# Rescheduling the kernel's opening: load order of activations and first modulation rows, rotary-angle arithmetic spread over the Vector queue, later Sin activations, and one weight split moved to GpSimd

A Trainium2 kernel in raw Bass, reviewed for correctness before it was run.

## The reference

~~~python
import jax, jax.numpy as jnp
from jax import lax
import numpy as np
D_MODEL = 1024
BATCH = 1
SEQ = 1024
DEPTH = 2
CHUNK = 64
N_MIXERS = 3
HEAD_DIM = 64
ROPE_THETA = 10000.0
NORM_EPS = 1e-6
SWA_HEADS = D_MODEL // HEAD_DIM
SWA_KV_HEADS = SWA_HEADS // 8
SWA_GROUP = SWA_HEADS // SWA_KV_HEADS
SWA_WINDOW = 128
SWA_WINDOW_CHUNKS = SWA_WINDOW // CHUNK
SWA_KEYS = SWA_WINDOW_CHUNKS * CHUNK
SWA_Q_WIDTH = SWA_HEADS * HEAD_DIM
SWA_KV_WIDTH = SWA_KV_HEADS * HEAD_DIM
GMLP_BLOCK = 128
GMLP_WIDTH = 2 * D_MODEL
GMLP_GROUPS = 8
GMLP_GROUP_WIDTH = GMLP_WIDTH // GMLP_GROUPS
SB_HEADS = D_MODEL // HEAD_DIM
SB_BLOCK = 128
MLP_HIDDEN = 4 * D_MODEL
N_SWA_LAYERS = (DEPTH + N_MIXERS - 1) // N_MIXERS
N_GMLP_LAYERS = (DEPTH + N_MIXERS - 2) // N_MIXERS
N_SB_LAYERS = (DEPTH + N_MIXERS - 3) // N_MIXERS
MAX_POS_OFFSET = 4096
kernel_name = 'hybrid_chunk_causal_swa_gmlp_stickbreaking_trunk'
def rms_norm(x, gain):
    xf = x.astype(jnp.float32)
    y = xf * lax.rsqrt(jnp.mean(xf * xf, axis=-1, keepdims=True) + NORM_EPS)
    return (y * gain.astype(jnp.float32)).astype(x.dtype)
def layer_norm(x, gain):
    xf = x.astype(jnp.float32)
    mu = jnp.mean(xf, axis=-1, keepdims=True)
    var = jnp.mean(jnp.square(xf - mu), axis=-1, keepdims=True)
    return ((xf - mu) * lax.rsqrt(var + NORM_EPS) * gain.astype(jnp.float32)).astype(x.dtype)
def rope(x, positions):
    d = x.shape[-1]
    inv_freq = ROPE_THETA ** (-jnp.arange(0, d, 2, dtype=jnp.float32) / d)
    ang = positions.astype(jnp.float32)[..., None] * inv_freq
    cos = jnp.cos(ang)[:, :, None, :]
    sin = jnp.sin(ang)[:, :, None, :]
    xf = x.astype(jnp.float32)
    x1, x2 = jnp.split(xf, 2, axis=-1)
    out = jnp.concatenate([x1 * cos - x2 * sin, x2 * cos + x1 * sin], axis=-1)
    return out.astype(x.dtype)
def swa_sink_attention(h, positions, w_qkv, q_gain, k_gain, sinks, w_o):
    B, S, _ = h.shape
    n_chunks = S // CHUNK
    q, k, v = jnp.split(h @ w_qkv, [SWA_Q_WIDTH, SWA_Q_WIDTH + SWA_KV_WIDTH], axis=-1)
    q = q.reshape(B, S, SWA_HEADS, HEAD_DIM)
    k = k.reshape(B, S, SWA_KV_HEADS, HEAD_DIM)
    v = v.reshape(B, S, SWA_KV_HEADS, HEAD_DIM)
    q = rope(rms_norm(q, q_gain), positions)
    k = rope(rms_norm(k, k_gain), positions)
    q = q.reshape(B, n_chunks, CHUNK, SWA_KV_HEADS, SWA_GROUP, HEAD_DIM)
    k = k.reshape(B, n_chunks, CHUNK, SWA_KV_HEADS, HEAD_DIM)
    v = v.reshape(B, n_chunks, CHUNK, SWA_KV_HEADS, HEAD_DIM)
    def shift(t, lag):
        if lag == 0:
            return t
        return jnp.pad(t, ((0, 0), (lag, 0), (0, 0), (0, 0), (0, 0)))[:, :n_chunks]
    lags = range(SWA_WINDOW_CHUNKS - 1, -1, -1)
    kk = jnp.concatenate([shift(k, j) for j in lags], axis=2)
    vv = jnp.concatenate([shift(v, j) for j in lags], axis=2)
    key_lag = (SWA_WINDOW_CHUNKS - 1) - jnp.arange(SWA_KEYS) // CHUNK
    valid = (jnp.arange(n_chunks)[:, None] - key_lag[None, :]) >= 0
    scores = jnp.einsum('bnqhgd,bnkhd->bnhgqk', q, kk).astype(jnp.float32) * (HEAD_DIM ** -0.5)
    scores = jnp.where(valid[None, :, None, None, None, :], scores, -jnp.inf)
    sink = sinks.astype(jnp.float32).reshape(SWA_KV_HEADS, SWA_GROUP)[None, None, :, :, None, None]
    m = jnp.maximum(jnp.max(scores, axis=-1, keepdims=True), sink)
    p = jnp.exp(scores - m)
    probs = p / (jnp.sum(p, axis=-1, keepdims=True) + jnp.exp(sink - m))
    o = jnp.einsum('bnhgqk,bnkhd->bnqhgd', probs.astype(vv.dtype), vv)
    return o.reshape(B, S, SWA_Q_WIDTH) @ w_o
def gmlp_spatial_gating(h, w_uv, v_gain, w_s, s_bias, w_o):
    B, S, _ = h.shape
    n_blocks = S // GMLP_BLOCK
    uv = jax.nn.gelu(h @ w_uv, approximate=False)
    u, v = jnp.split(uv, 2, axis=-1)
    v = layer_norm(v, v_gain)
    v = v.reshape(B, n_blocks, GMLP_BLOCK, GMLP_GROUPS, GMLP_GROUP_WIDTH)
    chunk_of = jnp.arange(GMLP_BLOCK) // CHUNK
    mask = chunk_of[None, :] <= chunk_of[:, None]
    w = jnp.where(mask[None], w_s, 0).astype(v.dtype)
    s = jnp.einsum('gij,bnjgc->bnigc', w, v) + s_bias.T[None, None, :, :, None].astype(v.dtype)
    return (u * s.reshape(B, S, GMLP_WIDTH)) @ w_o
def stick_breaking_attention(h, w_qkv, w_o):
    B, S, _ = h.shape
    q, k, v = jnp.split(h @ w_qkv, 3, axis=-1)
    q = q.reshape(B, S, SB_HEADS, HEAD_DIM)
    k = k.reshape(B, S, SB_HEADS, HEAD_DIM)
    v = v.reshape(B, S, SB_HEADS, HEAD_DIM)
    outs = []
    for n in range(S // SB_BLOCK):
        q0 = n * SB_BLOCK
        kl = q0 + SB_BLOCK
        z = jnp.einsum('bqhd,bkhd->bhqk', q[:, q0:kl], k[:, :kl]).astype(jnp.float32) * (HEAD_DIM ** -0.5)
        t_q = q0 + jnp.arange(SB_BLOCK)
        t_k = jnp.arange(kl)
        causal = t_k[None, :] < t_q[:, None]
        log_keep = jnp.where(causal, -jax.nn.softplus(z), 0.0)
        later = lax.cumsum(log_keep, axis=3, reverse=True) - log_keep
        a = jnp.where(causal, jnp.exp(jax.nn.log_sigmoid(z) + later), 0.0)
        outs.append(jnp.einsum('bhqk,bkhd->bqhd', a.astype(v.dtype), v[:, :kl]))
    o = jnp.concatenate(outs, axis=1).reshape(B, S, SB_HEADS * HEAD_DIM)
    return o @ w_o
def squared_relu_mlp(h, w1, w2):
    return jnp.square(jax.nn.relu(h @ w1)) @ w2
def setup_inputs(seed: int = 0) -> dict:
    key = jax.random.key(seed)
    ks = jax.random.split(key, 24)
    nrm = jax.random.normal
    f32 = jnp.float32
    D = D_MODEL
    x = nrm(ks[0], (BATCH, SEQ, D), f32)
    c = nrm(ks[1], (BATCH, D), f32)
    offsets = jax.random.randint(ks[2], (BATCH, 1), 0, MAX_POS_OFFSET, dtype=jnp.int32)
    positions = offsets + jnp.arange(SEQ, dtype=jnp.int32)[None, :]
    norm1_gain = 1.0 + 0.02 * nrm(ks[3], (DEPTH, D), f32)
    norm2_gain = 1.0 + 0.02 * nrm(ks[4], (DEPTH, D), f32)
    mod_w = nrm(ks[5], (DEPTH, D, 6 * D), f32) * (0.5 * D ** -0.5)
    mod_b = 0.02 * nrm(ks[6], (DEPTH, 6 * D), f32)
    swa_w_qkv = nrm(ks[7], (N_SWA_LAYERS, D, SWA_Q_WIDTH + 2 * SWA_KV_WIDTH), f32) * D ** -0.5
    swa_q_gain = 1.0 + 0.02 * nrm(ks[8], (N_SWA_LAYERS, HEAD_DIM), f32)
    swa_k_gain = 1.0 + 0.02 * nrm(ks[9], (N_SWA_LAYERS, HEAD_DIM), f32)
    swa_sinks = 0.5 * nrm(ks[10], (N_SWA_LAYERS, SWA_HEADS), f32)
    swa_w_o = nrm(ks[11], (N_SWA_LAYERS, SWA_Q_WIDTH, D), f32) * SWA_Q_WIDTH ** -0.5
    gmlp_w_uv = nrm(ks[12], (N_GMLP_LAYERS, D, 2 * GMLP_WIDTH), f32) * D ** -0.5
    gmlp_v_gain = 1.0 + 0.02 * nrm(ks[13], (N_GMLP_LAYERS, GMLP_WIDTH), f32)
    gmlp_w_s = nrm(ks[14], (N_GMLP_LAYERS, GMLP_GROUPS, GMLP_BLOCK, GMLP_BLOCK), f32) * GMLP_BLOCK ** -0.5
    gmlp_s_bias = 1.0 + 0.1 * nrm(ks[15], (N_GMLP_LAYERS, GMLP_GROUPS, GMLP_BLOCK), f32)
    gmlp_w_o = nrm(ks[16], (N_GMLP_LAYERS, GMLP_WIDTH, D), f32) * GMLP_WIDTH ** -0.5
    sb_w_qkv = nrm(ks[17], (N_SB_LAYERS, D, 3 * SB_HEADS * HEAD_DIM), f32) * D ** -0.5
    sb_w_o = nrm(ks[18], (N_SB_LAYERS, SB_HEADS * HEAD_DIM, D), f32) * (SB_HEADS * HEAD_DIM) ** -0.5
    mlp_w1 = nrm(ks[19], (DEPTH, D, MLP_HIDDEN), f32) * D ** -0.5
    mlp_w2 = nrm(ks[20], (DEPTH, MLP_HIDDEN, D), f32) * MLP_HIDDEN ** -0.5
    return {'x': x, 'c': c, 'positions': positions,
            'norm1_gain': norm1_gain, 'norm2_gain': norm2_gain, 'mod_w': mod_w, 'mod_b': mod_b,
            'swa_w_qkv': swa_w_qkv, 'swa_q_gain': swa_q_gain, 'swa_k_gain': swa_k_gain,
            'swa_sinks': swa_sinks, 'swa_w_o': swa_w_o,
            'gmlp_w_uv': gmlp_w_uv, 'gmlp_v_gain': gmlp_v_gain, 'gmlp_w_s': gmlp_w_s,
            'gmlp_s_bias': gmlp_s_bias, 'gmlp_w_o': gmlp_w_o,
            'sb_w_qkv': sb_w_qkv, 'sb_w_o': sb_w_o,
            'mlp_w1': mlp_w1, 'mlp_w2': mlp_w2}
def reference(x, c, positions, norm1_gain, norm2_gain, mod_w, mod_b,
              swa_w_qkv, swa_q_gain, swa_k_gain, swa_sinks, swa_w_o,
              gmlp_w_uv, gmlp_v_gain, gmlp_w_s, gmlp_s_bias, gmlp_w_o,
              sb_w_qkv, sb_w_o, mlp_w1, mlp_w2):
    cond = jax.nn.silu(c)
    for i in range(DEPTH):
        mod = (cond @ mod_w[i] + mod_b[i])[:, None, :]
        shift1, scale1, gate1, shift2, scale2, gate2 = jnp.split(mod, 6, axis=-1)
        h = rms_norm(x, norm1_gain[i]) * (1 + scale1) + shift1
        kind, slot = i % N_MIXERS, i // N_MIXERS
        if kind == 0:
            y = swa_sink_attention(h, positions, swa_w_qkv[slot], swa_q_gain[slot],
                                   swa_k_gain[slot], swa_sinks[slot], swa_w_o[slot])
        elif kind == 1:
            y = gmlp_spatial_gating(h, gmlp_w_uv[slot], gmlp_v_gain[slot], gmlp_w_s[slot],
                                    gmlp_s_bias[slot], gmlp_w_o[slot])
        else:
            y = stick_breaking_attention(h, sb_w_qkv[slot], sb_w_o[slot])
        x = x + gate1 * y
        h = rms_norm(x, norm2_gain[i]) * (1 + scale2) + shift2
        x = x + gate2 * squared_relu_mlp(h, mlp_w1[i], mlp_w2[i])
    return x
_drawn_inputs = setup_inputs
def setup_inputs(seed=0):
    import zlib
    import numpy as np
    out = dict(_drawn_inputs(seed))
    spreads = {}
    factors = {'norm1_gain': 8.0,
     'norm2_gain': 4.695,
     'swa_q_gain': 8.0,
     'swa_k_gain': 8.0,
     'swa_sinks': 8.0,
     'gmlp_v_gain': 8.0,
     'gmlp_s_bias': 2.919}
    for name, (base, spread) in spreads.items():
        noise = np.random.default_rng([zlib.crc32(name.encode()), seed]).standard_normal(out[name].shape)
        drawn = base * np.exp(spread * noise) if base else spread * noise
        out[name] = __import__('jax').numpy.asarray(drawn.astype(out[name].dtype))
    for name, factor in factors.items():
        out[name] = (out[name] * factor).astype(out[name].dtype)
    return out
~~~

## The kernel before

This version passed the check below.

Parts that the change does not touch are left out, as marked.

~~~python
import concourse.bass as bass
from concourse import mybir
from contextlib import ExitStack
D = 1024
S = 1024
P = 128
KC = D // P
HALF = 512
HEADS, KV, HD = 16, 2, 64
GROUP = HEADS // KV
CHUNK = 64
NCH = S // CHUNK
PAD = CHUNK
HIDDEN = 4 * D
MLP_GROUPS = HIDDEN // D
GWIDTH = 2 * D
VCH = GWIDTH // P
EPS = 1e-6
MAGIC = 12582912.0
TWO_PI_1 = 6.28125
TWO_PI_2 = 0.0019350051879882812
TWO_PI_3 = 3.019915981956753e-07
PI = 3.1415925
TWO_PI = 6.283185307179586
LAG = 3
ROWS_BY_TENSOR = 1
U_K, U_Q, U_V = 0, 1, KC + 1
Q_ORDER = (0, 2, 1, 3)
STEPS = 2 * NCH
QSLOTS = 6
U_WO = KC + 2
PLAIN_PAIRS = 2
MLP_UNITS = 2 * PLAIN_PAIRS + KC
U_FAST = [U_WO + 2 * KC + (MLP_UNITS + KC) * layer for layer in range(3)]
W_FIRST = U_FAST[0] - KC
W_GV = W_FIRST + 2 * KC * MLP_GROUPS
W_GU = W_GV + VCH
W_SECOND = W_GU + 4 * KC
PRODUCTS = 7
DOWN_PAIRS = KC // 2
BANK = (0, 1, 0, 1, 0, 2, 0)
FRESH = (0, 1, 5)
WRITES = ((0, 0), (1, 1), (0, 1), (0, 1), (1, 1), (0, 0), (1, 0))
AFTER = {3: 3, 4: 2, 5: 1}
U_SECOND = U_WO + KC
SCALED = ((0, 1), (2, 3), (4,), (5, 6), (7,), (8, 9), (), ())
LATE_ROWS = ((0, 0, 1, 2, 1, 2, 2), (0, 0, 1, 0, 1, 1, 2, 1, 2))
LATE_ORDER = (0, 1, 2, 3, 4, 5, 6, 7, 14, 15, 8, 9, 10, 11, 12, 13)
HIGHS = tuple(tuple(k for k in ks if k < KC) for ks in SCALED)
O_B11, O_T1, O_T2, O_B22, O_T3, O_B21, O_T4, O_B12 = range(8)
BLOCKS = (O_B12, O_B22, O_B11, O_B21)
OUTPUTS = 7
QUADS = 4
POOL_LOWS = 3
UP_PAIRS = MLP_GROUPS * QUADS
FAST_UP = UP_PAIRS - PLAIN_PAIRS
DOWN_GROUPS = (MLP_GROUPS - 1, 1, MLP_GROUPS)
FIRST_OUT = (0, VCH // 2, 0)
OUT_BLOCKS = 4
ALL_PAIRS = tuple(FAST_UP + g * DOWN_PAIRS for g in DOWN_GROUPS)
A11, A12, A21, A22 = range(4)
S_1, S_2, S_4, S_3 = range(4)
SUM_OF = {S_3: 1, S_1: 2, S_2: 3, S_4: 4}
COUPLE_SUM = {S_1: 0, S_2: 2, S_4: 4, S_3: 6}
COUPLE_PLACE = {S_1: 0, S_2: 2, S_4: 0, S_3: 2}
ROWS_AT = (3, 4, 6, 7, 9, 10, 12, 13)
V_FAST = VCH // 2 - PLAIN_PAIRS
V_ROWS = ((0, 1, 1, 0, 2, 2, 2), (1, 2, 1, 2, 2, 0, 0), (0, 1, 1, 1, 2, 2, 2),
          (1, 1, 1, 2, 2, 0, 0), (0, 1, 1, 1, 2, 2, 2), (1, 1, 1, 2, 2, 0, 0))
COLUMNS_AFTER = ((1, 6), (3, 6), (5, 6))
GATE_ROWS = (9, 11, 13, 14, 15, 16, 18, 20)
TURNS_AFTER = ((0, 5), (0, 6), (1, 1), (1, 2))
BLENDS = ((4, 5, 7, 8), (3, 4, 6, 7)) + 6 * ((2, 3, 5, 6),)
GATED = (0, 1, 2, 4, 3, 5, 7, 6)
GO_ORDER = (0, 2, 4, 6, 1, 3, 5, 7)
CLOSE = {O_B11: 0, O_B21: 1, O_B12: 2, O_B22: 3}
BEFORE = {2: 0, 3: 1, 4: 2, 6: 4}
PLACED = ((0, 0, 0), (1, 0, 0), (1, 4, 1), (0, 4, 1), (1, 0, 1), (0, 4, 0), (1, 4, 0))
PREPARED = {1: 1, 2: 2, 4: 3, 6: 4}
SHIFT1, SCALE1, GATE1, SHIFT2, SCALE2, GATE2 = range(6)
PARTS = 12
def build(nc, x_in, c_in, pos_in, weights, mod_w, cols, mats, ws_in, bias_in, q_dram, v_dram, out):
    f32, f32r, i32 = mybir.dt.float32, mybir.dt.float32r, mybir.dt.int32
    ALU = mybir.AluOpType
    ACT = mybir.ActivationFunctionType
    X = mybir.AxisListType.X
    ctx = ExitStack()
    with ctx:
        def sb(name, shape, dt=f32, where=ctx):
            return where.enter_context(nc.sbuf_tensor(name, shape, dt))
        def sem(name):
            return ctx.enter_context(nc.semaphore(name))
# ... lines 93 to 142 left out
        hid_dram = [nc.dram_tensor(f"hid_dram{i}", (UP_PAIRS, OUTPUTS + 1, P, HALF), f32, kind="Internal").ap() for i in range(3)]
        pp = [ctx.enter_context(nc.psum_tensor(f"pp{i}", [P, S], f32)) for i in range(4)]
# ... lines 145 to 153 left out
        sel_q = colt[:, sink0 + 8:sink0 + 12]
        sel_k = colt[:, sink0 + 12:sink0 + 14]
        raw_in = [sem("raw_in0"), sem("raw_in1")]
        hi_done, lo_done = sem("hi_done"), sem("lo_done")
        gemm = sem("gemm")
        evac = [sem("evac0"), sem("evac1")]
        c_ld, const_in = sem("c_ld"), sem("const_in")
        x_ld = [sem(f"x_ld{i}") for i in range(4)]
        mf_in = [sem(f"mf_in{i}") for i in range(2 * KC)]
        pos_s, pos_f, pos_b = sem("pos_s"), sem("pos_f"), sem("pos_b")
        first_used, row_cols, inv_done = sem("first_used"), sem("row_cols"), sem("inv_done")
        dv = sem("dv")
        cexp, angle, trig = sem("cexp"), sem("angle"), sem("trig")
        mt_in = [sem("mt_in0"), sem("mt_in1")]
        mt_used = sem("mt_used")
        mf_used = sem("mf_used")
        mod_mm, mod_done = sem("mod_mm"), sem("mod_done")
        sq_done, ss_done = sem("sq_done"), sem("ss_done")
        ss_mm, sd_done, rs_done = sem("ss_mm"), sem("sd_done"), sem("rs_done")
# ... lines 173 to 207 left out
        RING_MLP, RING_GV = 2 * KC, 4 * KC
# ... lines 209 to 425 left out
        fast = [Layer(layer) for layer in range(3)]
        block = ctx.enter_context(nc.Block())
        @block.sync
        def _(sp):
            sp.dma_start(cond[:, 0, :], c_in).then_inc(c_ld, 16)
            sp.dma_start(colt[:, :], cols).then_inc(const_in, 16)
            sp.dma_start(ones[:, :], mats[:, 1, :]).then_inc(const_in, 16)
            sp.dma_start(ident[:, :], mats[:, 0, :]).then_inc(const_in, 16)
            sp.dma_start(qa[0:1, 0, :].bitcast(i32), pos_in[0:1, :]).then_inc(pos_s, 16)
            for i in range(4):
                sp.dma_start(x[:, 2 * i:2 * i + 2, :], x_in[:, 2 * i:2 * i + 2, :]).then_inc(x_ld[i], 16)
            for q in range(2 * KC):
                sp.dma_start(mod_first[:, q, :], mod_w[(q + KC) % (2 * KC)]).then_inc(mf_in[q], 16)
            for s in range(2):
                sp.dma_start(w_raw[:, s, :, :], weights[(KC, 0)[s]]).then_inc(raw_in[s], 16)
            def load_block(pair, s, skip=0):
                sp.wait_ge(lo_done, pair * 2 + (s - 1))
                sp.dma_start(w_raw[:, s, :, :], weights[pair * 2 + (s + skip)]).then_inc(raw_in[s], 16)
            def load_blocks(first, last, skip):
                with sp.Fori(first, last) as pair:
                    for s in range(2):
                        load_block(pair, s, skip)
            def load_fast(L):
# ... lines 449 to 513 left out
                for pair in range(PLAIN_PAIRS):
                    for s in range(2):
                        sp.wait_ge(lo_done, 2 * (L.first + pair) + s - 1)
                        sp.dma_start(w_raw[:, s, :, :], weights[L.up_row(pair, s)]).then_inc(raw_in[s], 16)
                sp.wait_ge(lo_done, 2 * (L.first + PLAIN_PAIRS) - 1)
                load_quad(0, A11)
                load_quad(0, A12)
                sp.wait_ge(lo_done, 2 * (L.first + PLAIN_PAIRS))
                load_quad(0, A21)
                load_quad(0, A22)
# ... lines 524 to 619 left out
        def _(pool):
            def split_lo(pair, s):
                pool.wait_ge(hi_done, pair * 2 + (s + 1))
                nc.gpsimd.tensor_tensor(out=w_lo[:, s, :, :], in0=w_raw[:, s, :, :],
                                        in1=w_hi[:, s, :, :].bitcast(f32), op=ALU.subtract).then_inc(lo_done, 1)
            nc.gpsimd.memset(kf[:, 0:PAD], 0.0).then_inc(pads, 1)
            nc.gpsimd.memset(vt[:, 0:PAD], 0.0).then_inc(v_pad, 1)
            pool.wait_ge(pads, 1)
            pool.wait_ge(v_pad, 1)
            with pool.Fori(1, U_WO // 2) as pair:
                for s in range(2):
                    split_lo(pair, s)
            split_lo(U_WO // 2, 0)
            def normalise(t, b):
                pool.wait_ge(p_sum, t + 1)
                nc.gpsimd.tensor_tensor(out=pr[:, b, :, 0:P], in0=pr[:, b, :, 0:P],
                                        in1=small[:, b, 3, :].unsqueeze(2).to_broadcast([P, 4, P]),
                                        op=ALU.mult).then_inc(p_norm, 1)
            with pool.Fori(0, NCH // 2) as m:
                for b in range(4):
                    normalise(m * 4 + b, b)
            split_lo(U_WO // 2, 1)
            def fast_weights(L):
# ... lines 643 to 685 left out
                def weight_low(n, t):
                    pool.wait_ge(w_high, L.products_done(n, t))
                    nc.gpsimd.tensor_tensor(out=L.weight_quad(w_lo, n, t), in0=L.weight_source(n, t),
                                            in1=L.weight_quad(w_hi, n, t).bitcast(f32), op=ALU.subtract).then_inc(w_low_p, 1)
                def second_low(part):
                    ks = slice(QUADS * part, QUADS * part + QUADS)
                    return nc.gpsimd.tensor_tensor(out=w_lo[:, 0, ks, :], in0=w_raw[:, 0, ks, :],
                                                   in1=w_hi[:, 0, ks, :].bitcast(f32), op=ALU.subtract)
                pool.wait_ge(half_high, L.layer + 1)
                second_low(0).then_inc(half_low, 1)
                pool.wait_ge(hi_done, 2 * L.first + 3)
                second_low(1).then_inc(lo_done, 1)
                split_lo(L.first + 1, 1)
                for r in (S_3, S_1, S_2):
# ... lines 700 to 746 left out
            def split_units(first, last):
                pool.wait_ge(lo_done, first * 2)
                with pool.Fori(first, last) as pair:
                    for s in range(2):
                        split_lo(pair, s)
            split_units(U_WO // 2 + 1, U_SECOND // 2 + 1)
            for L in fast:
                pool.wait_ge(lo_done, 2 * L.first + 2)
                fast_weights(L)
                if L.closes:
                    split_units(L.first + PLAIN_PAIRS, L.first + PLAIN_PAIRS + DOWN_PAIRS + 1)
        @block.scalar
        def _(act):
            def split_hi(pair, s):
                act.wait_ge(raw_in[s], pair * 16 + 16)
                if not static(pair) or pair:
                    act.wait_ge(gemm, pair * 2 + (s - 1))
                nc.scalar.activation(w_hi[:, s, :, :], w_raw[:, s, :, :], ACT.Copy).then_inc(hi_done, 1)
            def load_mod(q, slot, tile=None):
                if not static(q) or q >= 2:
                    act.wait_ge(mt_used, q - 1)
                late = 0 if static(q) and q < RING_MLP else 2 * KC
                act.dma_start((mod_t if tile is None else tile)[:, slot, :], mod_w[q + (2 * KC + late)]).then_inc(mt_in[slot], 16)
            def square(k, s):
                nc.scalar.activation(tmp[:, s, :], x[:, bass.ds(k, 1), :].rearrange("p a s -> p (a s)"),
                                     ACT.Square).then_inc(sq_done, 1)
            def deviations(n, half):
                act.wait_ge(ss_mm, 2 * n + half + 1)
                nc.scalar.activation(root[:, 4 * half:4 * half + 4], pp[2][:, HALF * half:HALF * half + 4], ACT.Sqrt,
                                     bias=eps, scale=1.0 / D).then_inc(sd_done, 1)
            def norm(n):
                act.wait_ge(mod_done, 3 * n + 2)
# ... lines 779 to 808 left out
                with act.Fori(0, KC // 2) as i:
                    for s in range(2):
                        high(i * 2 + s, s, 1)
            act.wait_ge(c_ld, 16)
            nc.scalar.activation(cond[:, 1, :], cond[:, 0, :], ACT.Exp, scale=-1.0).then_inc(cexp, 1)
            for k in range(KC):
                if k % 2 == 0:
                    act.wait_ge(x_ld[k // 2], 16)
                nc.scalar.activation(square_tile(k), x[:, k, :], ACT.Square).then_inc(sq_done, 1)
            act.wait_ge(angle, 1)
            nc.scalar.activation(cos[:, :], cos[:, :], ACT.Sin).then_inc(trig, 1)
            nc.scalar.activation(sin[:, :], sin[:, :], ACT.Sin).then_inc(trig, 1)
            act.wait_ge(const_in, 48)
            nc.scalar.activation(root[:, 0:1], eps, ACT.Sqrt)
            act.wait_ge(ss_done, KC)
            for half in range(2):
                nc.scalar.activation(tmp[0:1, 1, columns_of(half)], pp[0][0:1, columns_of(half)], ACT.Sqrt,
                                     bias=eps[0:1, :], scale=1.0 / D).then_inc(sd_done, 1)
            for half in range(2):
                act.wait_ge(inv_done, half + 1)
                nc.scalar.activation(mod_t[:, 0, columns_of(half)].rearrange("p (b m) -> p b m", m=P),
                                     inv[:, 4 * half:4 * half + 4].unsqueeze(2).to_broadcast([P, 4, P]),
# ... lines 831 to 834 left out
            def head_roots(c, heads):
                act.wait_ge(q_ss, c + 1)
                nc.scalar.activation(root[:, 0:heads * KC], pp[2][:, 0:heads * KC], ACT.Sqrt,
                                     bias=eps, scale=1.0 / HD).then_inc(q_sd, 1)
                act.wait_ge(q_rc, c + 1)
                spread = tmp[:, 1, :].rearrange("p (b r h d) -> p b r h d", b=KC, h=heads, d=HD // 2)
# ... lines 841 to 855 left out
            load_mod(1, 1)
            act.wait_ge(gemm, U_K + 1)
            nc.scalar.activation(tmp[:, 0, :], pp[0][:, :], ACT.Square).then_inc(q_sq, 1)
            nc.scalar.activation(qa[:, 0, :], pp[0][:, :], ACT.Copy, scale=kgain).then_inc(evac[0], 1)
            split_hi(1, 0)
            act.wait_ge(evac[0], 1)
            act.dma_start(qb[0:64, 0, :], qa[64:128, 0, :]).then_inc(k_swap, 16)
            act.dma_start(qb[64:128, 0, :], qa[0:64, 0, :]).then_inc(k_swap, 16)
            first_copy(0)
            head_roots(0, KV)
            load_mod(2, 0)
            load_mod(3, 1)
            first_square(0)
            for j in range(4):
                slot = 1 - j % 2
                act.wait_ge(gemm, U_Q + 2 * j + 2)
                nc.scalar.activation(qb[:, slot, :], pp[0][:, :], ACT.Copy).then_inc(evac[0], 1)
                act.wait_ge(q_bc, j + 1)
                act.wait_ge(evac[0], j + 2)
# ... lines 875 to 934 left out
            for part in range(2):
                act.dma_start(mod_late[:, KC * part:KC * part + KC, :],
                              mod_w[4 * KC + KC * part:4 * KC + KC * part + KC].rearrange("q p s -> p q s")).then_inc(late_in[part], 16)
            closing(U_WO // 2, 1)
            def fast_mlp(L):
                def weight_high(n, t):
# ... lines 941 to 948 left out
                    else:
                        act.wait_ge(gemm, 2 * L.first + 2 * PLAIN_PAIRS - 1 + t // 2)
                    nc.scalar.activation(L.weight_quad(w_hi, n, t), L.weight_source(n, t), ACT.Copy).then_inc(w_high, 1)
                def rectify(out, src):
                    nc.scalar.activation(out, src, ACT.Relu).then_inc(f_relu, 1)
# ... lines 954 to 984 left out
                def gate_row(k):
                    if k >= 2:
                        act.wait_ge(mt_used, RING_GV + 6 * KC + k - 1)
                    elif k == 0:
                        act.wait_ge(mod_mm, PARTS - 1)
                        act.wait_ge(sp_mm, 2 * VCH)
                    act.dma_start(tmp[:, k % 2, :], mod_w[(PARTS - 1) * KC + k]).then_inc(mt_in[k % 2], 16)
                def gelu(j, b):
                    nc.scalar.activation(v_block(j, b), v_source(j, b), ACT.Gelu).then_inc(v_gelu, 1)
# ... lines 994 to 1217 left out
        def _(dve):
# ... lines 1219 to 1223 left out
            V = nc.vector
            def scale_add(tile, k, counter):
                V.scalar_tensor_tensor(out=mod_acc[:, :], in0=tile, scalar=cond[:, 2, bass.ds(k, 1)],
                                       in1=mod_acc[:, :], op0=ALU.mult, op1=ALU.add).then_inc(counter, 1)
            def mod_step(q, k, slot, loads, tile=None):
                dve.wait_ge(mt_in[slot], loads * 16)
# ... lines 1230 to 1243 left out
            def deviations(n, half):
                dve.wait_ge(sd_done, 2 * n + half + 1)
                own(V.reciprocal(inv[:, 4 * half:4 * half + 4], root[:, 4 * half:4 * half + 4]))
                V.tensor_copy(mod_t[:, 0, columns_of(half)].rearrange("p (b m) -> p b m", m=P),
                              inv[:, 4 * half:4 * half + 4].unsqueeze(2).to_broadcast([P, 4, P])).then_inc(rb_done, 1)
            def gains(n):
                dve.wait_ge(mod_done, 3 * n + 2)
# ... lines 1251 to 1253 left out
            def closing(pair0, n, gate, late=False, first=None):
                def residual_half(i, s, half):
# ... lines 1256 to 1258 left out
                    V.scalar_tensor_tensor(out=xn, in0=pp[s][:, columns_of(half)], scalar=mod[:, gate, bass.ds(i * 2 + s, 1)],
                                           in1=xn, op0=ALU.mult, op1=ALU.add).then_inc(evac[s], 1)
                def add_half(i, s, half):
                    before = i * 2 + (squares(n, half) - KC + s)
                    dve.wait_ge(sq_done, before + 1)
                    dve.wait_ge(ss_done, before)
                    V.tensor_tensor(out=sumsq[:, columns_of(half)], in0=sumsq[:, columns_of(half)],
                                    in1=tmp[:, s, columns_of(half)], op=ALU.add).then_inc(ss_done, 1)
                def split_lo(u):
                    seq = pair0 * 2 + KC + u + 2
                    dve.wait_ge(hi_done, seq + 1)
                    dve.wait_ge(lo_done, seq)
                    V.tensor_tensor(out=w_lo[:, u % 2, :, :], in0=w_raw[:, u % 2, :, :],
                                    in1=w_hi[:, u % 2, :, :].bitcast(f32), op=ALU.subtract).then_inc(lo_done, 1)
                def done(i, s, half):
                    residual_half(i, s, half)
# ... lines 1275 to 1283 left out
                def scaled_tile(k, s, half):
                    if n:
                        return g_f[:, bass.ds(k, 1), columns_of(half)].rearrange("p a s -> p (a s)")
                    return tmp[:, s, columns_of(half)]
                def scaled(k, s, half):
                    V.scalar_tensor_tensor(out=scaled_tile(k, s, half),
                                           in0=x[:, bass.ds(k, 1), columns_of(half)].rearrange("p a s -> p (a s)"),
                                           scalar=amp[:, n, bass.ds(k, 1)], in1=pp[2][:, columns_of(half)],
                                           op0=ALU.mult, op1=ALU.mult).then_inc(t_done, 1)
                def low(k, s, half):
                    dve.wait_ge(nh_done, k + split_count(n, half, 0))
                    h_k = h_hi[:, bass.ds(k, 1), columns_of(half)].rearrange("p a s -> p (a s)")
                    V.scalar_tensor_tensor(out=h_lo[:, bass.ds(k, 1), columns_of(half)].rearrange("p a s -> p (a s)"),
                                           in0=scaled_tile(k, s, half), scalar=mod[:, 3 * n, bass.ds(k, 1)],
                                           in1=h_k.bitcast(f32), op0=ALU.add, op1=ALU.subtract).then_inc(h_done, 1)
                if late:
                    for u in range(KC):
# ... lines 1301 to 1316 left out
                for u in range(KC):
# ... lines 1318 to 1321 left out
                    if u == 0:
                        dve.wait_ge(bc_done, 2 * n + 1)
                    for k in SCALED[u]:
                        if k >= 2:
# ... lines 1326 to 1334 left out
                if late:
                    late_rows(LATE_ROWS[1][KC])
                dve.wait_ge(bc_done, 2 * n + 2)
                scaled(0, 0, 1)
                scaled(1, 1, 1)
# ... lines 1340 to 1347 left out
            own(V.memset(inv[:, :], 0.0))
            dve.wait_ge(cexp, 1)
            own(V.tensor_scalar(cond[:, 1, :], cond[:, 1, :], 1.0, None, ALU.add))
            own(V.reciprocal(cond[:, 1, :], cond[:, 1, :]))
            own(V.tensor_tensor(out=cond[:, 2, :], in0=cond[:, 0, :], in1=cond[:, 1, :], op=ALU.mult))
            dve.wait_ge(pos_s, 16)
            V.tensor_copy(qa[0:1, 1, :], qa[0:1, 0, :].bitcast(i32)).then_inc(pos_f, 1)
            dve.wait_ge(const_in, 48)
            own(V.tensor_scalar(qgain[:, :], colt[:, o:o + 2], HD ** -0.5, None, ALU.mult))
            dve.wait_ge(pos_b, 1)
            own(V.tensor_scalar(sin[:, :], pp[1][:, :], inv_freq, None, ALU.mult))
            own(V.tensor_scalar(cos[:, :], sin[:, :], 1.0 / TWO_PI, MAGIC, ALU.mult, ALU.add))
            own(V.tensor_scalar(cos[:, :], cos[:, :], MAGIC, None, ALU.subtract))
            for part in (TWO_PI_1, TWO_PI_2, TWO_PI_3):
                own(V.scalar_tensor_tensor(out=sin[:, :], in0=cos[:, :], scalar=-part, in1=sin[:, :],
                                           op0=ALU.mult, op1=ALU.add))
            own(V.tensor_scalar(sin[:, :], sin[:, :], -PI, PI, ALU.max, ALU.min))
            own(V.scalar_tensor_tensor(out=cos[:, :], in0=sin[:, :], scalar=-1.0, in1=sin[:, :],
                                       op0=ALU.mult, op1=ALU.max))
            V.tensor_scalar(cos[:, :], cos[:, :], -1.0, PI / 2, ALU.mult, ALU.add).then_inc(angle, 1)
            def first_row(q, n):
                acc = mod_acc[:, :] if q < KC else qa[:, 0, :]
                k = q % KC
                dve.wait_ge(mf_in[q], 16)
                if n:
                    dve.wait_ge(first_used, n)
                if q in (0, KC + ROWS_BY_TENSOR):
                    V.tensor_scalar(acc, mod_first[:, q, :], cond[:, 2, k:k + 1], None, ALU.mult).then_inc(first_used, 1)
                else:
                    V.scalar_tensor_tensor(out=acc, in0=mod_first[:, q, :], scalar=cond[:, 2, k:k + 1],
                                           in1=acc, op0=ALU.mult, op1=ALU.add).then_inc(first_used, 1)
            def first_part(count, part, bias_row):
                dve.wait_ge(mod_mm, count)
                V.tensor_reduce(out=col_sum[:, :], in_=pp[3][:, :].rearrange("p (k c) -> p k c", c=P), axis=X,
                                op=ALU.add).then_inc(col_summed, 1)
                dve.wait_ge(col_summed, count)
                V.tensor_tensor(out=mod[:, part, :], in0=col_sum[:, :], in1=bias_row, op=ALU.add).then_inc(mod_done, 1)
            def first_low(s):
                dve.wait_ge(hi_done, s + 1)
                V.tensor_tensor(out=w_lo[:, s, :, :], in0=w_raw[:, s, :, :],
                                in1=w_hi[:, s, :, :].bitcast(f32), op=ALU.subtract).then_inc(lo_done, 1)
            def scaled(k, s):
                if not static(k) or k >= 2:
                    dve.wait_ge(h_done, k - 1)
                V.scalar_tensor_tensor(out=tmp[:, s, :], in0=x[:, bass.ds(k, 1), :].rearrange("p a s -> p (a s)"),
                                       scalar=amp[:, 0, bass.ds(k, 1)], in1=pp[2][:, :],
                                       op0=ALU.mult, op1=ALU.mult).then_inc(t_done, 1)
            def low(k, s):
                dve.wait_ge(nh_done, k + 1)
                V.scalar_tensor_tensor(out=h_lo[:, bass.ds(k, 1), :].rearrange("p a s -> p (a s)"),
                                       in0=tmp[:, s, :], scalar=mod[:, 0, bass.ds(k, 1)],
                                       in1=h_hi[:, bass.ds(k, 1), :].rearrange("p a s -> p (a s)").bitcast(f32),
                                       op0=ALU.add, op1=ALU.subtract).then_inc(h_done, 1)
            for q in range(KC):
                first_row(q, q)
            rows = [KC + ROWS_BY_TENSOR + i for i in range(KC - ROWS_BY_TENSOR)]
            first_row(rows[0], KC)
            first_row(rows[1], KC + 1)
            for half in range(2):
                dve.wait_ge(ss_mm, half + 1)
                V.reciprocal(inv[:, 4 * half:4 * half + 4], pp[2][:, HALF * half:HALF * half + 4]).then_inc(inv_done, 1)
            first_row(rows[2], KC + 2)
            first_row(rows[3], KC + 3)
            first_part(1, SCALE1, mod_b(SCALE1))
            dve.wait_ge(mod_done, 1)
            own(V.scalar_tensor_tensor(out=amp[:, 0, :], in0=mod[:, SCALE1, :], scalar=1.0, in1=ngain(0),
                                       op0=ALU.add, op1=ALU.mult))
            first_row(rows[4], KC + 4)
            first_row(rows[5], KC + 5)
            dve.wait_ge(row_cols, 1)
            own(V.tensor_tensor(out=shift_b[:, :], in0=pp[1][:, 0:KC], in1=mod_b(SHIFT1), op=ALU.add))
            first_row(rows[6], KC + 6)
            dve.wait_ge(bc_done, 2)
            scaled(0, 0)
            scaled(1, 1)
            first_part(2, SHIFT1, shift_b[:, :])
            first_low(0)
            dve.wait_ge(mod_done, 2)
            low(0, 0)
            scaled(2, 0)
            low(1, 1)
            first_low(1)
            scaled(3, 1)
            with dve.Fori(1, KC // 2 - 1) as i:
                for s in range(2):
                    low(i * 2 + s, s)
                    scaled(i * 2 + (s + 2), s)
            low(KC - 2, 0)
            low(KC - 1, 1)
            V.memset(mod_acc[:, :], 0.0).then_inc(acc_zero, 1)
            dve.wait_ge(acc_zero, 1)
            mod_q = [0]
            def mods(count):
                for _ in range(count):
                    q = mod_q[0]
                    mod_step(q, q % KC, q % 2, q // 2 + 1)
                    mod_q[0] += 1
            def head_reciprocals(c, heads):
                dve.wait_ge(q_sd, c + 1)
                V.reciprocal(inv[:, 0:heads * KC], root[:, 0:heads * KC]).then_inc(q_rc, 1)
            head_reciprocals(0, KV)
            mods(2)
            dve.wait_ge(trig, 2)
            dve.wait_ge(k_swap, 32)
            own(V.tensor_tensor(out=oa[:, 0, :], in0=qa[:, 0, :], in1=cos[:, :], op=ALU.mult))
# ... lines 1453 to 1455 left out
            dve.wait_ge(q_bc, 1)
            V.tensor_tensor(out=oa[:, 0, :], in0=oa[:, 0, :], in1=pp[2][:, :], op=ALU.mult).then_inc(k_roped, 2)
            def sinks(t):
                V.tensor_copy(score_tile(t)[:, :, :, P:P + 1], sink_columns(0)).then_inc(sinks_in, 1)
            def normed(j, parts=(oa, ob)):
                dve.wait_ge(q_turned, j + 1)
                dve.wait_ge(q_bc, j + 2)
                for part in parts:
                    V.tensor_tensor(out=part[:, 1 - j % 2, :], in0=part[:, 1 - j % 2, :], in1=pp[2][:, :],
                                    op=ALU.mult).then_inc(q_cs, 1)
            for j in range(4):
                slot = 1 - j % 2
# ... lines 1468 to 1496 left out
            def sums(t):
# ... lines 1498 to 1502 left out
                dve.wait_ge(p_tot, t + 1)
                V.reciprocal(small[:, b, 3, :], small[:, b, 2, :]).then_inc(p_sum, 1)
            def maxima(t):
                b = t % 4
# ... lines 1507 to 1515 left out
                V.tensor_reduce(out=small[:, b, 0, :].rearrange("p (a b) -> p a b", a=2), in_=sc[:, :, :, lo:], axis=X,
                                op=ALU.max, negate=True).then_inc(p_max, 1)
            def probs_copy(t):
                dve.wait_ge(p_tr, t + 1)
# ... lines 1520 to 1522 left out
            def out_low(u):
                dve.wait_ge(o_hi, u + 1)
                V.tensor_tensor(out=out_tokens(h_lo, u), in0=out_bank(u), in1=out_tokens(h_hi, u).bitcast(f32),
                                op=ALU.subtract).then_inc(o_lo, 1)
            for t in range(STEPS + 5):
                if t < STEPS:
# ... lines 1529 to 1539 left out
            def fast_mlp(L):
                def combine_inputs():
# ... lines 1542 to 1544 left out
                    V.tensor_tensor(out=g_f[:, 0:QUADS, early], in0=g_f[:, 0:QUADS, late], in1=g_f[:, 0:QUADS, early],
                                    op=ALU.subtract).then_inc(t_sum, 1)
                    dve.wait_ge(t_sum, L.sums + 1)
                    for k in range(QUADS):
                        V.scalar_tensor_tensor(out=g_f[:, k, late], in0=g_f[:, QUADS + k, late], scalar=shift_d[:, k:k + 1],
                                               in1=g_f[:, k, late], op0=ALU.add, op1=ALU.subtract).then_inc(t_sum, 1)
                    if not L.gated:
                        plain_squares(0, (pp[3], pp[0]), (tmp[:, 0, :], tmp[:, 1, :]))
                        plain_diffs(0)
                    for k in range(QUADS):
                        dve.wait_ge(t_sum, L.sums + 2 + k)
                        V.scalar_tensor_tensor(out=g_f[:, QUADS + k, late], in0=g_f[:, QUADS + k, late],
                                               scalar=shift[:, QUADS + k:QUADS + k + 1], in1=g_f[:, k, early],
                                               op0=ALU.add, op1=ALU.subtract).then_inc(t_sum, 1)
                    for k in range(QUADS):
                        dve.wait_ge(t_sum, L.sums + 6 + k)
                        V.scalar_tensor_tensor(out=g_f[:, QUADS + k, early], in0=g_f[:, QUADS + k, early],
                                               scalar=shift[:, QUADS + k:QUADS + k + 1], in1=g_f[:, QUADS + k, late],
                                               op0=ALU.add, op1=ALU.subtract).then_inc(t_sum, 1)
                op_lows = [L.lows_ready(-1, PRODUCTS - 1) - len(PREPARED)]
                def operand_low(t):
                    op_lows[0] += 1
                    dve.wait_ge(op_high, op_lows[0])
                    V.tensor_tensor(out=L.operand(t, "lo"), in0=L.operand(t, "f"), in1=L.operand(t, "hi").bitcast(f32),
                                    op=ALU.subtract).then_inc(op_low, 1)
                def weight_low(n, t):
                    dve.wait_ge(w_high, L.products_done(n, t))
                    V.tensor_tensor(out=L.weight_quad(w_lo, n, t), in0=L.weight_source(n, t),
                                    in1=L.weight_quad(w_hi, n, t).bitcast(f32), op=ALU.subtract).then_inc(w_low_v, 1)
                def squared(j, o, src, by):
                    V.scalar_tensor_tensor(out=L.output(j, o), in0=src, scalar=0.0, in1=by, op0=ALU.max, op1=ALU.mult).then_inc(u_quad, 1)
# ... lines 1576 to 1917 left out
        def _(pe):
            T = nc.tensor
# ... lines 1920 to 1988 left out
            def opening_pair(pair, n, tiles=(None, None)):
                for s in range(2):
                    if tiles[0] is None:
                        ready(pair, s)
                    else:
                        pe.wait_ge(lo_done, pair * 2 + (s + 1))
                        if s == 1:
                            pe.wait_ge(evac[0], pair)
# ... lines 1997 to 2015 left out
                last.then_inc(gemm, 1)
            def mod_columns(part, counter, count, acc=None, tile=None):
                pe.wait_ge(counter, count)
                if part is not None:
# ... lines 2020 to 2034 left out
            def token_squares(n, half):
                pe.wait_ge(ss_done, squares(n, half))
                for b in range(4):
                    last = T.matmul(pp[2][:, HALF * half + b:HALF * half + b + 1],
                                    sumsq[:, HALF * half + P * b:HALF * half + P * b + P], shift_b[:, 0:1] if n == 3 else ones[:, 0:1],
                                    start=True, stop=True)
                last.then_inc(ss_mm, 1)
            def spread_norm(n, half):
                pe.wait_ge(rb_done, 2 * n + half + 1)
                for b in range(4 * half, 4 * half + 4):
                    last = T.transpose(pp[2][:, P * b:P * b + P], mod_t[:, 0, P * b:P * b + P], ident[:, :])
                last.then_inc(bc_done, 1)
            pe.wait_ge(const_in, 48)
            pe.wait_ge(pos_f, 1)
            for half in range(2):
                last = T.matmul(pp[1][:, columns_of(half)], ones[0:1, :], qa[0:1, 1, columns_of(half)],
                                start=True, stop=True)
            last.then_inc(pos_b, 1)
            for k in range(KC):
                pe.wait_ge(sq_done, k + 1)
                for half in range(2):
                    last = T.matmul(pp[0][:, columns_of(half)], ones[:, :], square_tile(k)[:, columns_of(half)],
                                    start=k == 0, stop=k == KC - 1)
                last.then_inc(ss_done, 1)
            for half in range(2):
                pe.wait_ge(sd_done, half + 1)
                for b in range(4):
                    at = HALF * half + P * b
                    last = T.matmul(pp[2][:, HALF * half + b:HALF * half + b + 1], tmp[0:1, 1, at:at + P], ones[0:1, 0:1],
                                    start=True, stop=True)
                last.then_inc(ss_mm, 1)
            mod_columns(0, first_used, KC)
            pe.wait_ge(angle, 1)
            for k in range(ROWS_BY_TENSOR):
                pe.wait_ge(mf_in[KC + k], 16)
            for b in range(KC):
                for k in range(ROWS_BY_TENSOR):
                    last = T.matmul(pp[1][:, b:b + 1], mod_first[:, KC + k, P * b:P * b + P], cond[:, 2, k:k + 1],
                                    start=k == 0, stop=k == ROWS_BY_TENSOR - 1)
            last.then_inc(row_cols, 1)
            for half in range(2):
                spread_norm(0, half)
# ... lines 2077 to 2175 left out
            def fast_mlp(L):
                def turn(k):
                    j, turned = k // 4, k % 4
                    pe.wait_ge(v_gelu, max(4 * j + 2 + turned // 2 * 2, 4))
                    if k >= 2:
                        pe.wait_ge(v_copied, k - 1)
# ... lines 2182 to 2296 left out
def kernel(x, c, positions, norm1_gain, norm2_gain, mod_w, mod_b, swa_w_qkv, swa_q_gain, swa_k_gain,
# ... lines 2298 to 2330 left out
    cols = np.concatenate(
        [columns(g) for g in (f["n1"][0], f["n2"][0], f["n1"][1], f["n2"][1])]
        + [columns(f["mb"].reshape(-1))]
        + [a[:, None] for a in (half[0], half[1], kgain, np.tile(freq, 4), np.full(P, EPS, np.float32))]
# ... lines 2335 to 2350 left out
    dram = {k: nc.dram_tensor(k, a.shape, mybir.dt.from_np(a.dtype), kind="ExternalInput").ap() for k, a in arrays.items()}
    q_dram = nc.dram_tensor("q_dram", (NCH, KV, HD, GROUP, CHUNK), mybir.dt.float32, kind="Internal").ap()
    v_dram = nc.dram_tensor("v_dram", (VCH, P, S), mybir.dt.float32, kind="Internal").ap()
    out = nc.dram_tensor("out", (KC, P, S), mybir.dt.float32, kind="ExternalOutput").ap()
# ... lines 2355 to 2358 left out
~~~

## The change

The change shortens the opening of the kernel, before the first projection can run. The SP queue interleaves the `x` tiles with the first modulation rows through `ARRIVALS`, so Vector can start the SCALE1 row sums while `x` is still arriving. The angle reduction is cut into pieces between `first_row` calls, and its last two steps, with the Sin activations, move behind the first normalised tiles. The tensor engine takes the SCALE1 column transposes in the middle of the square sums, a new semaphore `pos_used` frees `pp[1]` early, and GpSimd takes over the low half of the first weight block.

~~~diff
--- before.py
+++ after.py
@@ -23,8 +23,9 @@
 PI = 3.1415925
 TWO_PI = 6.283185307179586
 LAG = 3
 ROWS_BY_TENSOR = 1
+ARRIVALS = (0, 1, "x", 2, 3, "x", 4, 5, 6, 7, "x", "x", 8, 9, 10, 11, 12, 13, 14, 15)
 U_K, U_Q, U_V = 0, 1, KC + 1
 Q_ORDER = (0, 2, 1, 3)
 STEPS = 2 * NCH
 QSLOTS = 6
@@ -159,9 +160,9 @@
         evac = [sem("evac0"), sem("evac1")]
         c_ld, const_in = sem("c_ld"), sem("const_in")
         x_ld = [sem(f"x_ld{i}") for i in range(4)]
         mf_in = [sem(f"mf_in{i}") for i in range(2 * KC)]
-        pos_s, pos_f, pos_b = sem("pos_s"), sem("pos_f"), sem("pos_b")
+        pos_s, pos_f, pos_b, pos_used = sem("pos_s"), sem("pos_f"), sem("pos_b"), sem("pos_used")
         first_used, row_cols, inv_done = sem("first_used"), sem("row_cols"), sem("inv_done")
         dv = sem("dv")
         cexp, angle, trig = sem("cexp"), sem("angle"), sem("trig")
         mt_in = [sem("mt_in0"), sem("mt_in1")]
@@ -431,12 +432,15 @@
             sp.dma_start(colt[:, :], cols).then_inc(const_in, 16)
             sp.dma_start(ones[:, :], mats[:, 1, :]).then_inc(const_in, 16)
             sp.dma_start(ident[:, :], mats[:, 0, :]).then_inc(const_in, 16)
             sp.dma_start(qa[0:1, 0, :].bitcast(i32), pos_in[0:1, :]).then_inc(pos_s, 16)
-            for i in range(4):
-                sp.dma_start(x[:, 2 * i:2 * i + 2, :], x_in[:, 2 * i:2 * i + 2, :]).then_inc(x_ld[i], 16)
-            for q in range(2 * KC):
-                sp.dma_start(mod_first[:, q, :], mod_w[(q + KC) % (2 * KC)]).then_inc(mf_in[q], 16)
+            i = 0
+            for q in ARRIVALS:
+                if q == "x":
+                    sp.dma_start(x[:, 2 * i:2 * i + 2, :], x_in[:, 2 * i:2 * i + 2, :]).then_inc(x_ld[i], 16)
+                    i += 1
+                else:
+                    sp.dma_start(mod_first[:, q, :], mod_w[(q + KC) % (2 * KC)]).then_inc(mf_in[q], 16)
             for s in range(2):
                 sp.dma_start(w_raw[:, s, :, :], weights[(KC, 0)[s]]).then_inc(raw_in[s], 16)
             def load_block(pair, s, skip=0):
                 sp.wait_ge(lo_done, pair * 2 + (s - 1))
@@ -625,8 +629,9 @@
             nc.gpsimd.memset(kf[:, 0:PAD], 0.0).then_inc(pads, 1)
             nc.gpsimd.memset(vt[:, 0:PAD], 0.0).then_inc(v_pad, 1)
             pool.wait_ge(pads, 1)
             pool.wait_ge(v_pad, 1)
+            split_lo(0, 0)
             with pool.Fori(1, U_WO // 2) as pair:
                 for s in range(2):
                     split_lo(pair, s)
             split_lo(U_WO // 2, 0)
@@ -814,11 +819,8 @@
             for k in range(KC):
                 if k % 2 == 0:
                     act.wait_ge(x_ld[k // 2], 16)
                 nc.scalar.activation(square_tile(k), x[:, k, :], ACT.Square).then_inc(sq_done, 1)
-            act.wait_ge(angle, 1)
-            nc.scalar.activation(cos[:, :], cos[:, :], ACT.Sin).then_inc(trig, 1)
-            nc.scalar.activation(sin[:, :], sin[:, :], ACT.Sin).then_inc(trig, 1)
             act.wait_ge(const_in, 48)
             nc.scalar.activation(root[:, 0:1], eps, ACT.Sqrt)
             act.wait_ge(ss_done, KC)
             for half in range(2):
@@ -861,8 +863,12 @@
             act.wait_ge(evac[0], 1)
             act.dma_start(qb[0:64, 0, :], qa[64:128, 0, :]).then_inc(k_swap, 16)
             act.dma_start(qb[64:128, 0, :], qa[0:64, 0, :]).then_inc(k_swap, 16)
             first_copy(0)
+            act.wait_ge(angle, 1)
+            nc.scalar.activation(cos[:, :], cos[:, :], ACT.Sin).then_inc(trig, 1)
+            nc.scalar.activation(sin[:, :], sin[:, :], ACT.Sin).then_inc(trig, 1)
+            nc.scalar.activation(root[:, 4 * KC - 1:], eps, ACT.Sqrt)
             head_roots(0, KV)
             load_mod(2, 0)
             load_mod(3, 1)
             first_square(0)
@@ -1353,19 +1359,11 @@
             dve.wait_ge(pos_s, 16)
             V.tensor_copy(qa[0:1, 1, :], qa[0:1, 0, :].bitcast(i32)).then_inc(pos_f, 1)
             dve.wait_ge(const_in, 48)
             own(V.tensor_scalar(qgain[:, :], colt[:, o:o + 2], HD ** -0.5, None, ALU.mult))
-            dve.wait_ge(pos_b, 1)
-            own(V.tensor_scalar(sin[:, :], pp[1][:, :], inv_freq, None, ALU.mult))
-            own(V.tensor_scalar(cos[:, :], sin[:, :], 1.0 / TWO_PI, MAGIC, ALU.mult, ALU.add))
-            own(V.tensor_scalar(cos[:, :], cos[:, :], MAGIC, None, ALU.subtract))
-            for part in (TWO_PI_1, TWO_PI_2, TWO_PI_3):
+            def less_turns(part):
                 own(V.scalar_tensor_tensor(out=sin[:, :], in0=cos[:, :], scalar=-part, in1=sin[:, :],
                                            op0=ALU.mult, op1=ALU.add))
-            own(V.tensor_scalar(sin[:, :], sin[:, :], -PI, PI, ALU.max, ALU.min))
-            own(V.scalar_tensor_tensor(out=cos[:, :], in0=sin[:, :], scalar=-1.0, in1=sin[:, :],
-                                       op0=ALU.mult, op1=ALU.max))
-            V.tensor_scalar(cos[:, :], cos[:, :], -1.0, PI / 2, ALU.mult, ALU.add).then_inc(angle, 1)
             def first_row(q, n):
                 acc = mod_acc[:, :] if q < KC else qa[:, 0, :]
                 k = q % KC
                 dve.wait_ge(mf_in[q], 16)
@@ -1381,12 +1379,13 @@
                 V.tensor_reduce(out=col_sum[:, :], in_=pp[3][:, :].rearrange("p (k c) -> p k c", c=P), axis=X,
                                 op=ALU.add).then_inc(col_summed, 1)
                 dve.wait_ge(col_summed, count)
                 V.tensor_tensor(out=mod[:, part, :], in0=col_sum[:, :], in1=bias_row, op=ALU.add).then_inc(mod_done, 1)
-            def first_low(s):
-                dve.wait_ge(hi_done, s + 1)
-                V.tensor_tensor(out=w_lo[:, s, :, :], in0=w_raw[:, s, :, :],
-                                in1=w_hi[:, s, :, :].bitcast(f32), op=ALU.subtract).then_inc(lo_done, 1)
+            def second_low():
+                dve.wait_ge(hi_done, 2)
+                dve.wait_ge(lo_done, 1)
+                V.tensor_tensor(out=w_lo[:, 1, :, :], in0=w_raw[:, 1, :, :],
+                                in1=w_hi[:, 1, :, :].bitcast(f32), op=ALU.subtract).then_inc(lo_done, 1)
             def scaled(k, s):
                 if not static(k) or k >= 2:
                     dve.wait_ge(h_done, k - 1)
                 V.scalar_tensor_tensor(out=tmp[:, s, :], in0=x[:, bass.ds(k, 1), :].rearrange("p a s -> p (a s)"),
@@ -1397,45 +1396,56 @@
                 V.scalar_tensor_tensor(out=h_lo[:, bass.ds(k, 1), :].rearrange("p a s -> p (a s)"),
                                        in0=tmp[:, s, :], scalar=mod[:, 0, bass.ds(k, 1)],
                                        in1=h_hi[:, bass.ds(k, 1), :].rearrange("p a s -> p (a s)").bitcast(f32),
                                        op0=ALU.add, op1=ALU.subtract).then_inc(h_done, 1)
-            for q in range(KC):
+            first_row(0, 0)
+            first_row(1, 1)
+            dve.wait_ge(pos_b, 1)
+            V.tensor_scalar(sin[:, :], pp[1][:, :], inv_freq, None, ALU.mult).then_inc(pos_used, 1)
+            dve.wait_ge(pos_used, 1)
+            own(V.tensor_scalar(cos[:, :], sin[:, :], 1.0 / TWO_PI, MAGIC, ALU.mult, ALU.add))
+            own(V.tensor_scalar(cos[:, :], cos[:, :], MAGIC, None, ALU.subtract))
+            first_row(2, 2)
+            first_row(3, 3)
+            less_turns(TWO_PI_1)
+            less_turns(TWO_PI_2)
+            for q in range(4, KC):
                 first_row(q, q)
-            rows = [KC + ROWS_BY_TENSOR + i for i in range(KC - ROWS_BY_TENSOR)]
-            first_row(rows[0], KC)
-            first_row(rows[1], KC + 1)
-            for half in range(2):
-                dve.wait_ge(ss_mm, half + 1)
-                V.reciprocal(inv[:, 4 * half:4 * half + 4], pp[2][:, HALF * half:HALF * half + 4]).then_inc(inv_done, 1)
-            first_row(rows[2], KC + 2)
-            first_row(rows[3], KC + 3)
+            less_turns(TWO_PI_3)
             first_part(1, SCALE1, mod_b(SCALE1))
             dve.wait_ge(mod_done, 1)
             own(V.scalar_tensor_tensor(out=amp[:, 0, :], in0=mod[:, SCALE1, :], scalar=1.0, in1=ngain(0),
                                        op0=ALU.add, op1=ALU.mult))
-            first_row(rows[4], KC + 4)
-            first_row(rows[5], KC + 5)
+            own(V.tensor_scalar(sin[:, :], sin[:, :], -PI, PI, ALU.max, ALU.min))
+            for i in range(4):
+                first_row(KC + 1 + i, KC + i)
+            for half in range(2):
+                dve.wait_ge(ss_mm, half + 1)
+                V.reciprocal(inv[:, 4 * half:4 * half + 4], pp[2][:, HALF * half:HALF * half + 4]).then_inc(inv_done, 1)
+            for i in range(4, KC - 1):
+                first_row(KC + 1 + i, KC + i)
+            dve.wait_ge(bc_done, 2)
+            scaled(0, 0)
             dve.wait_ge(row_cols, 1)
             own(V.tensor_tensor(out=shift_b[:, :], in0=pp[1][:, 0:KC], in1=mod_b(SHIFT1), op=ALU.add))
-            first_row(rows[6], KC + 6)
-            dve.wait_ge(bc_done, 2)
-            scaled(0, 0)
+            first_part(2, SHIFT1, shift_b[:, :])
             scaled(1, 1)
-            first_part(2, SHIFT1, shift_b[:, :])
-            first_low(0)
             dve.wait_ge(mod_done, 2)
             low(0, 0)
+            second_low()
+            low(1, 1)
             scaled(2, 0)
-            low(1, 1)
-            first_low(1)
             scaled(3, 1)
             with dve.Fori(1, KC // 2 - 1) as i:
                 for s in range(2):
                     low(i * 2 + s, s)
                     scaled(i * 2 + (s + 2), s)
             low(KC - 2, 0)
             low(KC - 1, 1)
             V.memset(mod_acc[:, :], 0.0).then_inc(acc_zero, 1)
+            own(V.scalar_tensor_tensor(out=cos[:, :], in0=sin[:, :], scalar=-1.0, in1=sin[:, :],
+                                       op0=ALU.mult, op1=ALU.max))
+            V.tensor_scalar(cos[:, :], cos[:, :], -1.0, PI / 2, ALU.mult, ALU.add).then_inc(angle, 1)
             dve.wait_ge(acc_zero, 1)
             mod_q = [0]
             def mods(count):
                 for _ in range(count):
@@ -2055,17 +2065,18 @@
                 for half in range(2):
                     last = T.matmul(pp[0][:, columns_of(half)], ones[:, :], square_tile(k)[:, columns_of(half)],
                                     start=k == 0, stop=k == KC - 1)
                 last.then_inc(ss_done, 1)
+                if k == 3:
+                    mod_columns(0, first_used, KC)
             for half in range(2):
                 pe.wait_ge(sd_done, half + 1)
                 for b in range(4):
                     at = HALF * half + P * b
                     last = T.matmul(pp[2][:, HALF * half + b:HALF * half + b + 1], tmp[0:1, 1, at:at + P], ones[0:1, 0:1],
                                     start=True, stop=True)
                 last.then_inc(ss_mm, 1)
-            mod_columns(0, first_used, KC)
-            pe.wait_ge(angle, 1)
+            pe.wait_ge(pos_used, 1)
             for k in range(ROWS_BY_TENSOR):
                 pe.wait_ge(mf_in[KC + k], 16)
             for b in range(KC):
                 for k in range(ROWS_BY_TENSOR):
~~~

## The check

The check is the build for the chip, then a run in the instruction-level simulator with its race detector on. The run must end, and the outputs must be finite and agree with the reference within bounds. The ways it can end:

A. it passes
B. a data race: two accesses to the same memory (SBUF, PSUM or DRAM) that nothing orders, a PSUM bank conflict among them
C. a semaphore race: a wait that different increments can meet, or an increment or clear that is not ordered with a wait and can change what the wait sees
D. deadlock or hang: instructions wait on each other for ever, whether the build finds the cycle, the simulator stops, or the run times out
E. NaN or inf turns up in an output or on the way
F. wrong values: finite, but they differ from the reference by more than the check allows
G. a read of memory that was never written or still holds another tile's data, or an access out of bounds
H. the build refuses the kernel: no space, an operand or instruction that the hardware rules do not allow, or a check of the builder such as low-precision accumulation
I. the chip stops the program with an error

## The review, before the run

**`pp[1]`, the least trusted place at first sight.** PE writes the position broadcast (`pos_b`), Vector reads it into `sin`, and PE then overwrites columns 0 to 7 for `row_cols`. PE used to wait on `angle`; it now waits on `pos_used`, which is incremented by the only instruction that reads the broadcast. The later angle steps read only `sin` and `cos`. Vector reads `pp[1][:, 0:KC]` after `row_cols`. That read precedes `mod_done` 2 and every `low`, so the projection cannot overwrite it early.

**Angle chain on Vector.** Same-engine read-after-write needs a semaphore (the Trainium skill, "VectorE: DVE Perf Modes"). `sin` is covered by `dve.wait_ge(pos_used, 1)`. The two `cos` steps, the three `less_turns`, the clip and the absolute value are all in `own`. The last step increments `angle`. The arithmetic and its order are unchanged.

**Sin on ACT.** ACT waits for `angle` after `first_copy(0)`. Before that increment Vector's waits, up to `nh_done` 8, need only ACT work issued earlier, so there is no cycle. Vector uses `cos` only after `trig` 2. The next Vector wait on ACT, `q_sd`, comes after its `angle` increment.

**`first_used`.** Rows 0 to 7 use n = 0..7. Rows 9 to 15 use n = 8..14, for a total of 15. Row 9 is still the `tensor_scalar` that initialises `qa[:, 0, :]`. The position read of that tile is ordered before it through `pos_f`, PE and `pos_b`.

**`mod_columns` at k == 3.** PE waits for `first_used` 8. From its first row on, Vector reaches 8 with only `mf_in`, `pos_b` and its own waits, and `pos_b` is issued before the PE loop. The transposes go to `pp[3]`, while the open accumulation is in `pp[0]`. Written bits are cleared per bank (the Trainium skill, "PSUM — Partial Sum Buffer"), so the sums survive. `first_part(1)` reads `pp[3]` before rows 9 to 15, so a second transpose that waits for all 15 rows cannot overwrite it early.

**`lo_done`.** Pool increments to 1 after `hi_done` 1. `second_low` waits for `hi_done` 2 and `lo_done` 1, then increments to 2. Pool's second increment, to 3, waits for `hi_done` 3. That sits behind `gemm` 1, hence behind all the `low` calls, which Vector issues from before and after `second_low`; the last ones follow it. The increments are therefore ordered 1, 2, 3. SP reloads `w_raw` slot 0 at 1 and slot 1 at 2, each after its reader.

**The `scaled`/`low` order.** `scaled(2, 0)` waits for `h_done` 1 and `scaled(3, 1)` for 2; both are met by `low(0, 0)` and `low(1, 1)`. ACT's tiles 0 and 1 need `t_done` 2, supplied before `low(0, 0)`, once `mod_done` is 2. The doubtful point is whether ACT splits block 1 only after tile 2, because `second_low` now precedes `scaled(2, 0)`. That code is not shown, but the gap between the `rb_done` copy and `head_roots` holds only four lines, which fits both splits before `norm(0)`.

**Loads.** `ARRIVALS` holds 0 to 15 once each and four "x". Every tile keeps its own semaphore.

**Warm-up Sqrt.** `root[:, 4 * KC - 1:]` must be one column wide to match `eps`. Four heads need `4 * KC` columns, so a 32-wide `root` fits. The next write, `root[:, 0:16]`, does not overlap it. The following 32-column write comes after `q_rc`, which orders it.

**Aliases.** `mod_first` is fully consumed, including PE's row 8, before `mod_done` 2 lets ACT write `h_hi`. The early write of `w_lo` slot 0 follows `hi_done` 1; only an unseen overlap with `mod_first` could hurt it.

What remains to distrust is hidden code: the ACT split order, the width of `root`, and any foreign wait on `dv`, which is now one lower at later points.

A 0.89, B 0.04, C 0.02, D 0.02, E 0.005, F 0.005, G 0.005, H 0.01, I 0.005

Forecast: A.

## The result

The version passed the check. It also gave the right result on a Trainium2 chip.

## Which parts matter

Each of these was run through the same check:

- the change without its part at lines 435 to 629 (from `for i in range(4):`) of the kernel before: deadlocked ("DeadlockException: Deadlock detected! / simulate(): machine quiescent with 10 timeline(s) still parked — deadlock: /   core 0 I-11796: parked on SemWait { wait: SyncWait { sync_type: semaphore, id: 103, ant_name: Some("lo_done"), wait_mode: sem_ge_imm, wait_value: Some(1), wait_reg: None }, receive_overhead_ns: 12 }")

## Why

The check passed and the chip gave the right result. The riskiest places are the waits that changed owner and the work that moved past other waits.

**Two engines now make the first two `lo_done` increments.** Pool's `split_lo(0, 0)` waits for `hi_done` 1 and makes the first increment. Vector's `second_low` waits for `hi_done` 2 and `dve.wait_ge(lo_done, 1)`, then makes the second. Pool's next split, pair 1 block 0, waits for `hi_done` 3. On ACT that is `split_hi(1, 0)`, behind `gemm` 1, and the first product needs `low` tiles that Vector issues after `second_low`. The increments can therefore only come in the order 1, 2, 3.

The run with the part at lines 435 to 629 left out restores the old load order and also removes `split_lo(0, 0)`. It deadlocked with a timeline parked on `lo_done`, value 1. In code order Vector reaches `second_low` after `low(0, 0)` and before `low(1, 1)`. Pool, with nothing for block 0, goes from its memsets to `split_lo(1, 0)`. That waits on ACT, which waits on `gemm` 1. The first product needs the remaining `low` tiles, which Vector issues only after `second_low`; the PE waits for them are left out above. So, without Pool's first increment, every increment of `lo_done` sits behind Vector's wait for it. The message does not name the engine, and `load_block` for pair 1, block 0 waits for the same value.

Dropping Vector's wait on `lo_done` would be the opposite slip. Vector could then make the first increment while Pool still reads `w_raw` slot 0, and SP could reload that slot. Not run.

**`pp[1]`.** PE writes positions there, and the `sin` product is the only reader of that broadcast. It increments `pos_used`, and `pe.wait_ge(pos_used, 1)` stands before PE writes columns 0 to 7 again. With no wait there, the order would still follow from `first_used`: PE waits for 8 at k == 3, and Vector issues rows 2 to 7 after its own `pos_used` wait. The PE wait states the dependence directly and would matter if those rows moved. With the old `angle` wait kept, PE would hold back `row_cols`, while Vector waits on `row_cols` long before it increments `angle`: a deadlock. Neither was run.

**The Sin activations.** Left in their old place, ACT would wait for `angle` before the square roots behind `sd_done`. PE needs `sd_done` for `ss_mm`, and Vector waits on `ss_mm` long before `angle`. The change moves them behind `first_copy(0)`, after ACT's `gemm` 1 wait. Vector issues every `low` of this phase before the last angle steps, and its `q_sd` and `trig` waits come after the `angle` increment. Not run otherwise.

**`mod_columns` inside the square loop.** PE waits there for `first_used` 8. Rows 0 to 7 wait on `mf_in` and `first_used`, and the angle steps between them on `pos_b`, which PE increments before the loop. Vector's `ss_mm` waits come only after `first_part(1, ...)`. Had they been placed ahead of row 7, PE and Vector would have waited for each other. The transposes are read back from `pp[3]`, while the open sums are in `pp[0]`.

**Numbers.** The reduction keeps its order: turn count, three `less_turns`, clip, absolute value, last step. `cos` is overwritten by the absolute value only after the third `less_turns` has used it.

**Not settled.** Nothing shows the new load order alone. Each row and each `x` pair keeps its own semaphore, so the order should not affect values. The width of `root`, the body of `own` and ACT's split order are in lines left out; the passing runs are the main evidence for them.

## On a chip

A simulator pass leaves open how the engines line up in real time. The Trainium skill, "SBUF — State Buffer", says that a Vector instruction with two SBUF inputs contends with a GpSimd instruction that reads SBUF, as `low(0, 0)` and Pool's `split_lo(0, 0)` may. `second_low` itself runs after that split has finished and before Pool's next one. Here the chip run settled the values; no timings are shown.

## The review in hindsight

The forecast of a pass was right. The step that decided it was the `lo_done` count: Pool makes increment 1, Vector's `second_low` makes 2, increment 3, Pool's again, waits behind `gemm` 1. The run without `split_lo(0, 0)` fits the reading that Vector depends on Pool's increment, though its message names no engine. The `pos_used` paragraph, and the check that ACT's `angle` wait closes no cycle, agree with the code shown.

One sentence is muddled: the `low` calls "which Vector issues from before and after `second_low`; the last ones follow it". The point needed was only that `gemm` 1 requires a `low` issued after `second_low`, so increment 3, Pool's second, cannot come before Vector's.

The remaining doubts, ACT's split order, the width of `root` and waits on `dv`, concerned lines left out above, and the pass closed them.

## What to carry to other kernels

When one step of a counted sequence moves to another engine, recount the semaphore by owner: where every step adds 1, each value needs exactly one increment, and the new owner must reach it without waiting on what comes after the waiter. The run that left out Pool's increment, together with the new load order, deadlocked on that count. Where two engines share a counter, find the wait that fixes which of them increments first.
